# A change to a kernel

A Trainium2 kernel in raw Bass. Each change is traced through the code before it is run; then its result is given, and at the end why.

## The inputs

From the reference program:

~~~python
D_MODEL = 1024
BATCH = 1
SEQ = 256
DEPTH = 2
GRID_W = 64
N_EVEN = (DEPTH + 1) // 2
N_ODD = DEPTH // 2
D_FF = 4 * D_MODEL
NORM_EPS = 1e-6
SSD_HEAD_DIM = 64
SSD_WIDTH = D_MODEL
SSD_HEADS = SSD_WIDTH // SSD_HEAD_DIM
SSD_GROUPS = 2
SSD_STATE = 128
SSD_CONV = 5
SSD_CHUNK = 128
SSD_CONV_CH = SSD_WIDTH + 2 * SSD_GROUPS * SSD_STATE
NA_HEAD_DIM = 64
NA_WIDTH = D_MODEL
NA_HEADS = NA_WIDTH // NA_HEAD_DIM
NA_KH_MAX = 8
NA_KW = 16
AB_IN = SSD_WIDTH + SSD_CONV_CH + 2 * SSD_HEADS + 3 * NA_WIDTH
AB_MIX = SSD_WIDTH + NA_WIDTH
ML_HEADS = 8
ML_DV = 2 * D_MODEL // ML_HEADS
ML_DK = ML_DV // 2
ML_CHUNK = 128
ML_WIDTH = ML_HEADS * ML_DV
ML_QK = ML_HEADS * ML_DK
ML_IN = 2 * ML_QK + 2 * ML_WIDTH + 4 * ML_HEADS
_first_inputs = first_inputs
_narrow_inputs = first_inputs
MEM_LEN = 256
D_FF_2 = 2816
FFN_RES = 0.5
EPS = 1e-6
MIX_W = D_MODEL
CONV_W = D_MODEL // 4
CONV_LEN = 3
HG_HEAD_DIM = 64
HG_W = 3 * D_MODEL // 8
HG_HEADS = HG_W // HG_HEAD_DIM
CHUNK = 64
def setup_inputs(seed=0):
    out = dict(first_inputs(seed))
    for name, value in second_inputs(seed + 1).items():
        if name != "x":
            out[name + "_2"] = value
    return out
def setup_inputs(seed=0):
    import zlib
    import numpy as np
    out = dict(_drawn_inputs(seed))
    spreads = {}
    factors = {'ffn1_norm_2': 4.512,
     'conv_b_2': 5.649,
     'hgrn_lb_logits_2': 8.0,
     'hgrn_norm_2': 6.655,
     'rwkv_a0_2': 3.425,
     'rwkv_k_k_2': 8.0,
     'rwkv_ln_w_2': 8.0,
     'rwkv_ln_b_2': 8.0,
     'xattn_norm_2': 8.0,
     'mem_norm_2': 8.0,
     'ffn2_norm_2': 6.203,
     'final_norm_2': 2.806}
    for name, (base, spread) in spreads.items():
        noise = np.random.default_rng([zlib.crc32(name.encode()), seed]).standard_normal(out[name].shape)
        drawn = base * np.exp(spread * noise) if base else spread * noise
        out[name] = jnp.asarray(drawn.astype(out[name].dtype))
    for name, factor in factors.items():
        out[name] = (out[name] * factor).astype(out[name].dtype)
    return out
~~~

## The kernel

This version passes the check below. Parts that the changes do not touch are left out, as marked.

~~~python
import concourse.bass as bass
from concourse import mybir
F32 = mybir.dt.float32
I32 = mybir.dt.int32
ALU = mybir.AluOpType
ACT = mybir.ActivationFunctionType
AX = mybir.AxisListType
P = 128
L = 256
TB = L // P
D = 1024
DB = D // P
FF = 4 * D
NEG = -1.0e30
EPS = 1e-6
R = 4
SLOT = 4096
SSD_H, SSD_P = 16, 64
CONV_B = 12
NA_H, NA_D, GW, KH = 16, 64, 64, 4
ML_H, ML_DV = 8, 256
ADA_T = 6 * D // 512
ADA_0 = 4
POS_ZX = [4, 6, 8, 10, 12]
POS_DT = 14
POS_QK = [16, 18, 20, 21]
POS_V = [22, 23]
POS_AOUT = 36
POS_MLP = [40, 73]
POS_MQK = 56
POS_MG = POS_MQK + 4
POS_MVO = POS_MG + 1
POS_MOUT = POS_MVO + 8
POS_C = 89
C_TILES = 52
EV_ZX, EV_DT, EV_QK, EV_V = 0, 5, 6, 10
EV_MLP = [12, 33]
EV_MQK = 20
EV_MG = 24
EV_MVO = 25
EV_C = 41
O_F1, O_F1O, O_MIX, O_K, O_MO, O_V, O_Q, O_WO, O_F2, O_F2O = 0, 11, 17, 25, 27, 29, 31, 33, 35, 46
E_F1, E_MIX, E_K, E_V, E_Q, E_F2, C_EVS = 0, 11, 19, 21, 23, 25, 36
FB = 22
PACK = {}
# ... lines 46 to 49 left out
PACK_LB = 83
PACK_N = 89
LEVELS = (128, 64, 32, 16, 8, 4, 2, 1)
RW_C = 0.606531
HP = 3
PE_MARKS = [f"level{m}" for m in LEVELS[:-2]] + ["tokens"] + [f"level{m}" for m in LEVELS[-2:]] + \
# ... lines 56 to 61 left out
ACT_MARKS = ["lb_exp", "hg_exp", "hg_k", "hg_ln", "exp128", "exp64", "exp32", "hg_g", "att2_evac", "exp16", "exp8",
# ... lines 63 to 65 left out
DVE_MARKS = ["lb_arg", "hg_in", "hg_mix", "diff128", "diff64", "qk128", "diff32", "qk64", "diff16", "qk32",
# ... lines 67 to 72 left out
def loaded(pos):
    gated = lambda q: q >= POS_C and ((q - POS_C) % C_TILES < O_F1O or O_F2 <= (q - POS_C) % C_TILES < O_F2O)
    return 16 * sum(2 if gated(q) else 1 for q in range(pos % R, pos + 1, R))
def pos_ada(l, t):
    return 24 + t if l == 1 else t if t < ADA_0 else 2 * t - 3
def ada_on_vector(l, t):
    return t >= ADA_0 if l == 0 else t % 2 == 0
class Marks:
    def __init__(self, sem, names):
        self.sem, self.names, self.k = sem, list(names), 0
    def at(self, name, l):
        return l * len(self.names) + self.names.index(name) + 1
    def done(self, ins, name):
        assert self.names[self.k % len(self.names)] == name, (self.names[self.k % len(self.names)], name)
        self.k += 1
        ins.then_inc(self.sem, 1)
def build(nc, ctx, a, out):
    def sb(name, shape, dt=F32):
        return nc.alloc_sbuf_tensor(name, shape, dt)
    s = {}
    def sem(*names):
        for n in names:
            s[n] = nc.alloc_semaphore(n)
    sem("const", "packs", "pack_zero", "small", "x_in", "cols_T", "cols", "cond",
        "dve_chain", "act_chain", "pool_chain", "mod_in",
        "ada_ev", "ada_sum", "mod_rows", "mod_T", "coef", "gain_in", "gate_bc", "gate_done",
        "x_ready", "ssq", "y_ssq", "y_half", "xn_ready", "xn_T", "hT_act", "hT_dve",
        "ev_act", "ev_dve", "hid",
        "bias_mm", "bias_ev",
        "dt_ln", "U_ready", "U_T", "U_cols", "alog_e",
        "conv", "conv_silu", "z_silu", "X_T", "X_ev", "CB", "ss_arg", "ss_exp", "ss_M", "ss_y", "y_gated",
        "y_sq", "y_sum", "y_rs", "y_ssd",
        "na_s", "na_max", "na_exp", "na_p", "na_pT", "na_pT_ev", "na_o", "na_y",
        "gate_small", "perm", "g_IF", "g_neg", "g_ln", "g_rows2", "g_T", "g_cols", "head_gain",
        "o_sig", "o_gain", "ml_arg", "ml_S", "ml_exp", "ml_M", "ml_num", "ml_h", "ml_rs", "ml_y", "ml_yT",
        "ml_yT_act", "ml_yT_dve",
        "stored")
    sem("masks", "c_packs", "c_lowrank", "c_cols_T", "c_cols", "mem_in", "mem_ss", "mem_xn", "mem_T", "memT_act",
        "memT_dve", "final_in", "pe_mix", "act_mix", "dve_mix", "pool_mix", "xa_s", "xa_max", "xa_exp", "xa_p", "xa_pT",
        "xa_pT_act", "xa_pT_dve", "xa_o", "xa_y_act", "xa_y_dve", "out_ready")
    w_loaded = [nc.alloc_semaphore(f"w_loaded{i}") for i in range(R)]
    w_used = [nc.alloc_semaphore(f"w_used{i}") for i in range(R)]
# ... lines 115 to 119 left out
    gains = sb("gains", [P, 2, D])
    modrow = sb("modrow", [P, 3, 512])
    modpack = sb("modpack", [48, P])
    modT = sb("modT", [P, 2, 48])
    coef = sb("coef", [P, 2, 2, DB])
    cols = sb("cols", [P, 248])
    stat = sb("stat", [P, 16])
    ident = sb("ident", [P, P])
    ones = sb("ones", [P, P])
    tri = sb("tri", [P, 2, P])
# ... lines 130 to 135 left out
    ps = nc.alloc_psum_tensor("ps", [P, 8, 512], F32)
    def ring_k(slot, n):
        return ring[:, slot, 0:8 * n].rearrange("p (k n) -> p k n", n=n)
    def ring_o(slot, kb):
        return ring[:, slot, 0:kb * D].rearrange("p (k n) -> p k n", n=D)
# ... lines 141 to 146 left out
    ADA_BANK = [4, 2]
    relu = xn[:, :, :].rearrange("p b (u n) -> p (b u) n", u=2)
    X = xn[:, :, :]
# ... lines 150 to 160 left out
    C_ADAB, C_NG, C_CW, C_CB, C_SN, C_C = 0, 96, 160, 220, 232, 240
# ... lines 162 to 166 left out
    LV_MASK = {m: mk[:, i, :] for i, m in enumerate((1, 2, 4, 8, 16, 32, 64))}
# ... lines 168 to 235 left out
    def rounds(eng, n, body):
        full = n // R
        if full > 1:
            with eng.Fori(0, full) as i:
                for j in range(R):
                    body(j, i, i * R + j)
        rest = range(full * R if full > 1 else 0, n)
        for t in rest:
            body(t, 0, t)
# ... lines 245 to 247 left out
    def _(sp):
        def load(pos, i, dst, src, skip_wait=False):
            if pos >= R or not isinstance(i, int):
                sp.wait_ge(w_used[pos % R], pos // R + i)
            sp.dma_start(dst, src).then_inc(w_loaded[pos % R], 16)
        def cols_tiles(pos, n, w, c0=0):
            rounds(sp, n, lambda j, i, t: load(pos + j, i, ring_k((pos + j) % R, 512),
                                               w[:, :, bass.ds(t * 512 + c0, 512)]))
        def out_tiles(pos, n, w, kblocks=4):
            rounds(sp, n, lambda j, i, t: load(pos + j, i, ring_o((pos + j) % R, 4),
                                               w[:, bass.ds(t * 4, 4), :]))
        for t in range(R):
            load(t, 0, ring_k(t, 512), ada_w[0][:, :, t * 512:t * 512 + 512])
        def one_tile(pos, w, c0, n=512):
            load(pos, 0, ring_k(pos % R, n), w[:, :, c0:c0 + n])
        first = [(pos, w_in, 512 * t) for t, pos in enumerate(POS_ZX)] + [(POS_DT, w_in, 2560, 32)] + \
            [(pos, w_in, QKV0 + 512 * t) for t, pos in enumerate(POS_QK)] + \
            [(pos, w_in, QKV0 + 2048 + 512 * t) for t, pos in enumerate(POS_V)] + \
            [(pos_ada(0, t), ada_w[0], 512 * t) for t in range(ADA_0, ADA_T)]
        for tile in sorted(first, key=lambda f: f[0]):
            one_tile(*tile)
        cols_tiles(pos_ada(1, 0), ADA_T, ada_w[1])
        out_tiles(POS_AOUT, 4, w_outA)
        cols_tiles(POS_MLP[0], 8, w1[0])
# ... lines 272 to 278 left out
        def gated_tiles(pos, w):
            v = w.rearrange("(k p) (g n) -> p k g n", p=P, g=2)
            def one(j, i, t):
                sp.wait_ge(w_used[(pos + j) % R], (pos + j) // R + i)
                for g in range(2):
                    sp.dma_start(ring_k((pos + j) % R, 512)[:, :, 256 * g:256 * g + 256],
                                 v[:, :, g, bass.ds(t * 256, 256)]).then_inc(w_loaded[(pos + j) % R], 16)
            rounds(sp, FB // 2, one)
        def down_tiles(pos, w):
            out_tiles(pos, 5, w)
            load(pos + 5, 0, ring_o((pos + 5) % R, 2), w[:, 20:22, :])
# ... lines 290 to 307 left out
    def _(pool):
        chain = [0]
        def link(ins):
            chain[0] += 1
            ins.then_inc(s["pool_chain"], 1)
            pool.wait_ge(s["pool_chain"], chain[0])
        def keep(t, pattern, base, mult, fill, cmp=ALU.is_ge):
            link(pool.affine_select(out=t, in_=t, compare_op=cmp, fill=fill, base=base, pattern=pattern,
                                    channel_multiplier=mult))
        pool.memset(rpb_pack, 0.0).then_inc(s["pack_zero"], 1)
        pool.wait_ge(s["pack_zero"], 1)
        link(pool.memset(ident[:, :], 0.0))
        link(pool.memset(ones[:, :], 1.0))
        link(pool.memset(Urow[:, :], 0.0))
# ... lines 322 to 326 left out
        link(pool.memset(wmask, 0.0))
        keep(ident[:, :], [[-1, P]], 0, 1, 1.0, ALU.not_equal)
        keep(tri[:, 0, :], [[1, P]], 0, -1, NEG)
        keep(tri[:, 1, :], [[-1, P]], 0, 1, NEG)
        keep(dirs[:, 0:1], [[0, 1]], -16, 1, 1.0)
        keep(dirs[:, 1:2], [[0, 1]], -16, 1, 0.0)
        link(pool.memset(dirsB[:, 0:1], -1.0))
        link(pool.memset(dirsB[:, 1:2], 1.0))
        keep(dirsB[:, 0:1], [[0, 1]], -8, 1, 1.0)
        keep(dirsB[:, 1:2], [[0, 1]], -8, 1, 0.0)
        for half in range(2):
            keep(band[32 * half:32 * half + 31, :], [[1, 191]], -78 - 64 * half, 1, 1.0, ALU.not_equal)
        for half in range(2):
            v = wmask[64 * half:64 * half + 64, :]
            keep(v[:, 0:48], [[1, 48]], 8, -1, NEG)
            keep(v[:, 16:64], [[-1, 48]], 7 - 16, 1, NEG)
        pool.sem_inc(s["const"], 1)
        for l in range(2):
            for c in range(3):
                pool.wait_ge(s["ada_ev"], ADA_T * l + (4 if c == 0 and l == 0 else ADA_T))
                for q in range(4):
                    pool.dma_start(modpack[16 * c + 4 * q:16 * c + 4 * q + 4, :],
                                   modrow[32 * q:32 * q + 1, c, :].rearrange("o (r n) -> o r n", n=P))\
                        .then_inc(s["mod_rows"], 16)
        pool.wait_ge(s["x_ready"], 4)
        pool.memset(mv[:, :, :, 256:257], 1.0).then_inc(s["g_cols"], 1)
        pool.wait_ge(s["o_sig"], 1)
        pool.wait_ge(s["head_gain"], 16)
        for b in range(TB):
            ins = pool.tensor_tensor(mo[:, b, :], mo[:, b, :], xn[:, :, :].rearrange("p b n -> p (b n)"), ALU.mult)
        ins.then_inc(s["o_gain"], 1)
        pool.wait_ge(s["x_ready"], 6)
        for m, t in LV_MASK.items():
            v = t.rearrange("p (i u r) -> p i u r", u=2, r=m)
            link(pool.memset(t, 0.0))
# ... lines 362 to 380 left out
    def _(act):
        chain = [0]
        def link(ins):
            chain[0] += 1
            ins.then_inc(s["act_chain"], 1)
            act.wait_ge(s["act_chain"], chain[0])
        def rsqrt(dst, src, scale):
            link(act.activation(dst, src, ACT.Ln, bias=eps_c[0:dst.shape[0], :], scale=scale))
            return act.activation(dst, dst, ACT.Exp, scale=-0.5)
        def load_mod_bias(l):
            v = a["ada_b"][l].rearrange("(c q n) -> q c n", c=3, q=4)
            for q in range(4):
                act.dma_start(modrow[32 * q:32 * q + 1, :, :], v[q:q + 1]).then_inc(s["mod_in"], 16)
        act.dma_start(packs[0], a["ada_b"].rearrange("l (r n) -> (l r) n", n=P)).then_inc(s["packs"], 16)
        act.dma_start(packs[1][0:64], a["norm_g"].rearrange("l s (r n) -> (l s r) n", n=P)).then_inc(s["packs"], 16)
# ... lines 396 to 412 left out
        for i in range(2):
            act.dma_start(gains[:, i, :], a["norm_g"][0, 1 + 2 * i:2 + 2 * i, :].to_broadcast([P, D]))\
                .then_inc(s["gain_in"], 16)
        act.wait_ge(s["cols"], 1)
        act.activation(cT, cT, ACT.Silu).then_inc(s["cond"], 1)
        def table():
            link(act.activation(stat[:, 12:13], eps_c[:, :], ACT.Sqrt))
        def norm_stats(site, gated=None):
            table()
            for b in range(TB):
                if gated is not None:
                    if b == 0:
                        act.wait_ge(s["y_half"], site)
                    else:
                        act.wait_ge(w_used[gated % R], gated // R + 1)
                    link(act.activation(xn[:, b, :], ps[:, 2 * b:2 * b + 2, :], ACT.Square, accum_out=stat[:, 4 + b:5 + b]))
                    act.activation(stat[:, 6 + b:7 + b], stat[:, 4 + b:5 + b], ACT.Sqrt, bias=eps_c[:, :], scale=1.0 / D)\
                        .then_inc(s["y_ssq"], 1)
                if site == 0:
                    act.wait_ge(s["x_in"], 16)
                else:
                    act.wait_ge(s["x_ready"], 2 * site - 1 + b)
                link(act.activation(xn[:, b, :], x[:, b, :], ACT.Square, accum_out=stat[:, b:b + 1]))
                act.activation(stat[:, 2 + b:3 + b], stat[:, b:b + 1], ACT.Sqrt, bias=eps_c[:, :], scale=1.0 / D)\
                    .then_inc(s["ssq"], 1)
        def norm_out(site, A, B):
            for b in range(2):
                act.wait_ge(s["xn_T"], 4 * site + 2 * b + 1)
                for u in range(2):
                    k = 2 * b + u
                    ins = act.activation(hT[:, k, :], ps[:, 4 + b, u * L:(u + 1) * L], ACT.Identity,
                                         scale=A[:, k:k + 1], bias=B[:, k:k + 1] if B is not None else 0.0)
            ins.then_inc(s["hT_act"], 1)
        def tile_out(pos, ev, dst):
            act.wait_ge(w_used[pos % R], pos // R + 1)
            act.activation(dst, ps[:, 2 * (ev % 2), 0:512], ACT.Copy).then_inc(s["ev_act"], 1)
        def chan(t0, t):
            return pT[:, t0 + 4 * t:t0 + 4 * t + 2, :].rearrange("p b n -> p (b n)")
        norm_stats(0)
        act.wait_ge(s["coef"], 1)
        norm_out(0, coef[:, 0, 0, :], modT[:, 0, 0:8])
        for t in range(5):
            tile_out(POS_ZX[t], EV_ZX + t, chan(0, t))
        act.wait_ge(s["small"], 64)
        act.activation(small[0:32, 2:3], small[0:32, 1:2], ACT.Exp).then_inc(s["alog_e"], 1)
        act.wait_ge(w_used[POS_DT % R], POS_DT // R + 1)
        act.activation(dtw[:, 0, :], ps[0:32, 2 * (EV_DT % 2), 0:L], ACT.Identity, bias=small[0:32, 0:1])\
            .then_inc(s["ev_act"], 1)
        act.wait_ge(s["ev_dve"], EV_DT + 1)
        link(act.activation(dtw[:, 1, :], dtw[:, 1, :], ACT.Exp))
        act.activation(dtw[:, 1, :], dtw[:, 1, :], ACT.Ln, bias=1.0).then_inc(s["dt_ln"], 1)
        for t in range(4):
            tile_out(POS_QK[t], EV_QK + t, chan(20, t))
            if t > 0:
                act.wait_ge(s["conv"], t)
                act.activation(cvT[:, 4 * t - 4:4 * t, :], cvT[:, 4 * t - 4:4 * t, :], ACT.Silu)\
                    .then_inc(s["conv_silu"], 1)
        for t in range(2):
            tile_out(POS_V[t], EV_V + t, v_na[:, 0, 512 * t:512 * t + 512])
        act.wait_ge(s["ev_dve"], EV_ZX + 5)
        act.activation(pT[:, 0:8, :], pT[:, 0:8, :], ACT.Silu).then_inc(s["z_silu"], 1)
        for b in range(2):
            act.wait_ge(s["X_T"], b + 1)
            act.activation(X[:, 0, 512 * b:512 * b + 512], ps[:, 2 + b, :], ACT.Copy).then_inc(s["X_ev"], 1)
        act.wait_ge(s["mod_rows"], 192)
        act.wait_ge(s["gate_done"], 1)
        load_mod_bias(1)
        act.wait_ge(s["U_cols"], 1)
        for i in range(2 * SSD_H):
            h, d = i // 2, i % 2
            r = d * 16 + h
            n0 = L if d == 0 else P
            act.wait_ge(s["ss_arg"], i + 1)
            if i >= 2:
                act.wait_ge(s["ss_M"], i - 1)
            act.activation(ssE[:, i % 2, 0:n0], ps[:, i % 2, 0:n0], ACT.Exp, bias=Ucol[:, 0, 0, r:r + 1])
            act.activation(ssE[:, i % 2, n0:384], ps[:, i % 2, n0:384], ACT.Exp, bias=Ucol[:, 1, 0, r:r + 1])\
                .then_inc(s["ss_exp"], 1)
        act.wait_ge(s["y_gated"], 8)
        act.activation(cvT[:, 0:8, :], pT[:, 0:8, :], ACT.Square).then_inc(s["y_sq"], 1)
        act.wait_ge(s["y_sum"], 1)
        rsqrt(cvT[:, 8, :], ps[:, 4, 0:L], 1.0 / D).then_inc(s["y_rs"], 1)
        def na_probs(h):
            act.wait_ge(s["na_max"], h + 1)
            for b in range(TB):
                ins = act.activation(naS[:, h % 2, b * L:(b + 1) * L], naS[:, h % 2, b * L:(b + 1) * L], ACT.Exp,
                                     bias=naM[:, h % 2, b:b + 1], accum_out=naM[:, h % 2, 2 + b:3 + b])
            ins.then_inc(s["na_exp"], 1)
        def na_transposed(h):
            act.wait_ge(s["na_pT"], h + 1)
            if h >= 1:
                act.wait_ge(s["na_o"], h)
            act.activation(naPT[:, :, :], ps[:, 2 + h % 2, :], ACT.Copy).then_inc(s["na_pT_ev"], 1)
# ... lines 506 to 510 left out
        def mlp_out_act(l):
            def body(j, i, t):
                pos, ev = POS_MLP[l] + j, EV_MLP[l] + j
                act.wait_ge(w_used[pos % R], pos // R + 1 + i)
                act.activation(relu[:, j, :], ps[:, 2 * (ev % 2), :], ACT.Relu).then_inc(s["ev_act"], 1)
            rounds(act, 8, body)
        norm_stats(1, POS_AOUT + 3)
        act.wait_ge(s["coef"], 2)
        norm_out(1, coef[:, 0, 1, :], modT[:, 0, 24:32])
        mlp_out_act(0)
        norm_stats(2, POS_MLP[0] + 15)
        act.wait_ge(s["x_ready"], 4)
        for i in range(2):
            act.dma_start(gains[:, i, :], a["norm_g"][1, 1 + 2 * i:2 + 2 * i, :].to_broadcast([P, D]))\
                .then_inc(s["gain_in"], 16)
        act.dma_start(gate_bias[:, :], a["ml_gate_b"].rearrange("o g h -> (g h) o")).then_inc(s["gate_small"], 16)
        norm_out(2, coef[:, 1, 0, :], modT[:, 1, 0:8])
        act.wait_ge(s["hT_dve"], 3)
        act.dma_start(xn[:, :, :].rearrange("p b n -> p (b n)"), a["ml_head_norm"].to_broadcast([P, 2 * D]))\
# ... lines 530 to 553 left out
        def head_squares(h):
            act.wait_ge(s["ml_h"], 2 * h + 2)
            for b in range(TB):
                ins = act.activation(hid[:, 28 + 3 * b, :], mh[:, b, 256 * h:256 * h + 256], ACT.Square, accum_out=mstat[:, b, h:h + 1])
            link(ins)
        for i in range(2 * ML_H):
# ... lines 560 to 565 left out
            act.activation(mE[:, i % 2, n0:384], ps[:, i % 2, n0:384], ACT.Exp, bias=mcol[:, 1, 0, r:r + 1])\
                .then_inc(s["ml_exp"], 1)
            if i >= 5 and i % 2 == 1:
                head_squares((i - 5) // 2)
        head_squares(6)
# ... lines 571 to 585 left out
        def load_low_rank(l):
            act.dma_start(lowA[0:64], a["rwkv_w2_2"][l]).then_inc(s["c_lowrank"], 16)
            act.dma_start(lowA[64:128], a["rwkv_a2_2"][l]).then_inc(s["c_lowrank"], 16)
            act.dma_start(lowG, a["rwkv_g2_2"][l]).then_inc(s["c_lowrank"], 16)
        load_low_rank(0)
        mlp_out_act(1)
        def gated_out_act(ev0, pos0):
            def body(j, i, t):
                pos, ev = pos0 + j, ev0 + j
                act.wait_ge(w_used[pos % R], pos // R + 1 + i)
                act.activation(relu[:, j % 4, :], ps[:, 2 * (ev % 2), :], ACT.Silu).then_inc(s["ev_act"], 1)
            rounds(act, FB // 2, body)
        def mixer_act(l, p0, e0):
            mark = marks["act"].done
            DV, PV = (lambda n: at["dve"](n, l)), (lambda n: at["pe"](n, l))
            act.wait_ge(s["dve_mix"], DV("lb_arg"))
            mark(act.activation(lbc[:, 1:3, :], lbc[:, 1:3, :], ACT.Exp), "lb_exp")
            def proj_out(t):
                tile_out(p0 + O_MIX + t, e0 + E_MIX + t, flat(cpT[:, 4 * t:4 * t + 2, :]))
            def decay(n):
                m, v = LEVELS[n], (hgD, hgC)[n % 2]
                act.wait_ge(s["dve_mix"], DV(f"diff{m}"))
                mark(act.activation(v, v, ACT.Exp), f"exp{m}")
# ... lines 609 to 762 left out
    def _(pe):
        def weights(pos, i=0):
            pe.wait_ge(w_loaded[pos % R], loaded(pos) + i * (loaded(pos) - loaded(pos - R)) if pos >= R else 16)
        def banks_free(ev, i=0, per=0):
            if ev >= 2 or not isinstance(i, int):
                pe.wait_ge(s["ev_act"], ev - 1 + i * R)
                pe.wait_ge(s["ev_dve"], ev - 1 + i * R)
        def channel_tile(pos, ev, i=0, src=hT, between=None):
            weights(pos, i)
            banks_free(ev, i)
            w = ring_k(pos % R, 512)
            for m in range(4):
                o = ps[:, 2 * (ev % 2) + m // 2, (m % 2) * L:(m % 2 + 1) * L]
                for k in range(DB):
                    last = pe.matmul(o, w[:, k, m * P:(m + 1) * P], src[:, k, :], start=(k == 0), stop=(k == DB - 1))
                if m == 1 and between is not None:
                    between()
            last.then_inc(w_used[pos % R], 1)
        def token_tile(pos, ev, i=0, src=hT, bank=None):
            weights(pos, i)
            if bank is None:
                banks_free(ev, i)
                bank = 2 * (ev % 2)
            w = ring_k(pos % R, 512)
            for b in range(TB):
                for k in range(DB):
                    last = pe.matmul(ps[:, bank + b, :], src[:, k, b * P:(b + 1) * P], w[:, k, :],
                                     start=(k == 0), stop=(k == DB - 1))
            last.then_inc(w_used[pos % R], 1)
        def out_product(pos, n_k, src, ready):
            tiles = (n_k + 3) // 4
            for t in range(tiles):
# ... lines 795 to 797 left out
                for b in range(TB):
                    for kb in range(min(4, n_k - 4 * t)):
                        k = 4 * t + kb
                        for c in range(2):
                            last = pe.matmul(ps[:, 2 * b + c, :], src[:, k, b * P:(b + 1) * P],
                                             w[:, kb, c * 512:(c + 1) * 512], start=(k == 0), stop=(k == n_k - 1))
                    if t == tiles - 1 and b == 0:
                        last.then_inc(s["y_half"], 1)
                last.then_inc(w_used[(pos + t) % R], 1)
        def norm_transposes(site, first=None):
            for b in range(TB):
                pe.wait_ge(s["xn_ready"], 2 * site + b + 1)
                for bank in (0, 2, 1, 3):
                    if first is not None and b == 0:
                        first(bank)
                    for u in range(2):
                        k = 2 * bank + u
                        last = pe.transpose(ps[:, 4 + bank, u * L + b * P:u * L + (b + 1) * P],
                                            xn[:, b, k * P:(k + 1) * P], ident[:, :])
                    if b == 1:
                        last.then_inc(s["xn_T"], 1)
        def hT_ready(site):
            pe.wait_ge(s["hT_act"], site + 1)
            pe.wait_ge(s["hT_dve"], site + 1)
        def ada_tile(l, t):
            pos, n = pos_ada(l, t), 12 * l + t
            if n >= 2:
                pe.wait_ge(s["ada_ev"], n - 1)
            q = 32 * (t % 4)
            o = ps[q:q + 1, ADA_BANK[l] + n % 2, :]
            if ada_on_vector(l, t):
                pe.wait_ge(w_used[pos % R], pos // R + 1)
                pe.matmul(o, ones[:, 0:1], ada_acc[n % 4 // 2 if l else n % 2], start=True, stop=True)\
                    .then_inc(s["ada_sum"], 1)
            else:
                weights(pos)
                w = ring_k(pos % R, 512)
                for k in range(DB):
                    last = pe.matmul(o, cT[:, k:k + 1], w[:, k, :], start=(k == 0), stop=(k == DB - 1))
                last.then_inc(w_used[pos % R], 1)
        def mod_columns(l, n=48):
            pe.wait_ge(s["mod_rows"], 16 * (12 * l + n // 4))
            pe.transpose(ps[:, 4, 0:n], modpack[0:n, :], ident[0:n, 0:n]).then_inc(s["mod_T"], 1)
        def gate_rows(l):
            for i, t in enumerate((4, 5, 10, 11)):
                q, c = 32 * (t % 4), t // 4
                last = pe.matmul(ps[:, i, :], ones[q:q + 1, :], modrow[q:q + 1, c, :], start=True, stop=True)
            last.then_inc(s["gate_bc"], 1)
        def bias_group(g):
            if g >= 2:
                pe.wait_ge(s["bias_ev"], g - 1)
            for u in range(4):
                kc = 4 * g + u
                last = pe.matmul(ps[:, 6 + g % 2, 96 * u:96 * u + 96], band[:, 63 - kc:191 - kc], rpbT,
                                 start=True, stop=True)
            last.then_inc(s["bias_mm"], 1)
        pe.wait_ge(s["const"], 1)
        pe.wait_ge(s["packs"], 16 * (6 + 2 * NA_H))
        o = 0
        for pk in packs:
            n = pk.shape[0]
            pe.transpose(ps[:, 4, o:o + n], pk, ident[0:n, 0:n])
            o += n
        pe.transpose(ps[0:64, 5, 0:96], rpb_pack, ident[0:96, 0:96]).then_inc(s["cols_T"], 1)
        pe.wait_ge(s["cols"], 2)
        pe.wait_ge(s["cond"], 1)
        for g in range(4):
            bias_group(g)
        for t in range(ADA_0):
            ada_tile(0, t)
            bias_group(4 + t)
        mod_columns(0, 16)
        pe.wait_ge(s["coef"], 1)
        norm_transposes(0)
        hT_ready(0)
        for t in range(5):
            channel_tile(POS_ZX[t], EV_ZX + t)
            if t >= 1:
                ada_tile(0, 3 + t)
            if t < 4:
                bias_group(8 + 2 * t)
                bias_group(9 + 2 * t)
        weights(POS_DT)
        banks_free(EV_DT)
        w = ring_k(POS_DT % R, 32)
        for k in range(DB):
            last = pe.matmul(ps[0:32, 2 * (EV_DT % 2), 0:L], w[:, k, :], hT[:, k, :], start=(k == 0), stop=(k == DB - 1))
        last.then_inc(w_used[POS_DT % R], 1)
        ada_tile(0, 8)
        for t in range(4):
# ... lines 888 to 893 left out
        pe.wait_ge(s["ev_dve"], EV_V + 2)
        pe.wait_ge(s["ada_ev"], ADA_T)
        gate_rows(0)
        pe.wait_ge(s["conv_silu"], 3)
# ... lines 898 to 902 left out
        last.then_inc(s["CB"], 1)
        pe.wait_ge(s["gate_done"], 1)
        for b in range(TB):
            for c in range(2):
                for u in range(4):
                    last = pe.transpose(ps[:, (2 + c) if b == 0 else c, u * P:(u + 1) * P],
                                        cvT[:, 4 * c + u, b * P:(b + 1) * P], ident[:, :])
                last.then_inc(s["X_T"], 1)
        pe.wait_ge(s["U_ready"], 2)
        for b in range(TB):
            pe.transpose(ps[:, 5, 64 * b:64 * b + 32], Urow[0:32, b * P:(b + 1) * P], ident[0:32, 0:32])
            last = pe.transpose(ps[:, 5, 64 * b + 32:64 * b + 64], dtw[:, 2, b * P:(b + 1) * P], ident[0:32, 0:32])
        last.then_inc(s["U_T"], 1)
        pe.wait_ge(s["X_ev"], 4)
        mod_columns(0)
        pe.wait_ge(s["coef"], 2)
        def decay_arg(i):
            h, d = i // 2, i % 2
            if i >= 2:
                pe.wait_ge(s["ss_exp"], i - 1)
            sel = ident[:, d * 16 + h:d * 16 + h + 1].to_broadcast([P, P])
            o = ps[:, i % 2, :]
            if d == 0:
                pe.matmul(o[:, 0:L], sel, Urow[:, :], start=True, stop=False, skip_group_check=True)
                pe.matmul(o[:, L:384], sel, Urow[:, P:L], start=False, stop=False, skip_group_check=True)
            else:
                pe.matmul(o[:, 0:P], sel, Urow[:, 0:P], start=True, stop=False, skip_group_check=True)
                pe.matmul(o[:, P:384], sel, Urow[:, :], start=False, stop=False, skip_group_check=True)
            pe.matmul(o[:, 0:P], ident[:, :], tri[:, d, :], start=False, stop=False, skip_group_check=True)
            pe.matmul(o[:, L:384], ident[:, :], tri[:, d, :], start=False, stop=True, skip_group_check=True)\
                .then_inc(s["ss_arg"], 1)
        def ssd_y(i):
            h, d = i // 2, i % 2
            pe.wait_ge(s["ss_M"], i + 1)
            if i % 4 == 0 and i >= 8:
                pe.wait_ge(s["y_gated"], i // 4 - 1)
            rows = slice(64 * (h % 2), 64 * (h % 2) + 64)
# ... lines 940 to 951 left out
        for i in range(2 * SSD_H + 1):
            if i < 2 * SSD_H:
                decay_arg(i)
            if i >= 1:
                ssd_y(i - 1)
            if i < 32 and i % 8 in (1, 4, 6):
                ada_tile(1, t1)
                t1 += 1
# ... lines 960 to 963 left out
        pe.wait_ge(s["y_rs"], 1)
        pe.wait_ge(s["ada_ev"], 24)
        def na_scores(h):
            if h >= 2:
                pe.wait_ge(s["na_max"], h - 1)
            rows = slice(64 * (h % 2), 64 * (h % 2) + 64)
            for b in range(TB):
                last = pe.matmul(ps[:, h % 2, b * L:(b + 1) * L], pT[rows, 20 + h // 2, b * P:(b + 1) * P],
                                 pT[rows, 28 + h // 2, :], start=(b == 0), stop=(b == 1), skip_group_check=True)
            last.then_inc(s["na_s"], 1)
        def na_transposes(h):
            pe.wait_ge(s["na_p"], h + 1)
            if h >= 2:
                pe.wait_ge(s["na_pT_ev"], h - 1)
            for c in range(2):
                for b in range(TB):
                    last = pe.transpose(ps[:, 2 + h % 2, c * L + b * P:c * L + (b + 1) * P],
                                        naS[:, h % 2, b * L + c * P:b * L + (c + 1) * P], ident[:, :])
            last.then_inc(s["na_pT"], 1)
        def na_out(h):
            pe.wait_ge(s["na_pT_ev"], h + 1)
            if h % 2 == 0 and h >= 4:
                pe.wait_ge(s["na_y"], h // 2 - 1)
            rows = slice(64 * (h % 2), 64 * (h % 2) + 64)
            for c in range(2):
                last = pe.matmul(ps[rows, 4 + (h // 2) % 2, 0:L], v_na[:, c, 64 * h:64 * h + 64], naPT[:, c, :],
                                 start=(c == 0), stop=(c == 1))
            last.then_inc(s["na_o"], 1)
# ... lines 992 to 1002 left out
        def mlp(l, site):
            norm_transposes(site)
            hT_ready(site)
            rounds(pe, 8, lambda j, i, t: channel_tile(POS_MLP[l] + j, EV_MLP[l] + j, i))
            pe.wait_ge(s["ev_act"], EV_MLP[l] + 8)
            pe.wait_ge(s["ev_dve"], EV_MLP[l] + 8)
            def ready(t):
                pe.wait_ge(s["hid"], 8 * l + t + 1)
            out_product(POS_MLP[l] + 8, 32, hid, ready)
# ... lines 1012 to 1015 left out
        hT_ready(2)
        pe.wait_ge(s["gate_done"], 2)
        for t in range(4):
            channel_tile(POS_MQK + t, EV_MQK + t)
# ... lines 1020 to 1056 left out
        def ml_scores(h):
            if h >= 2:
                pe.wait_ge(s["ml_M"], 2 * h - 2)
            for b in range(TB):
                last = pe.matmul(ps[:, 2 + h % 2, b * L:(b + 1) * L], mkT[:, h, b * P:(b + 1) * P], mqT[:, h, :],
                                 start=(b == 0), stop=(b == 1), skip_group_check=True)
            last.then_inc(s["ml_S"], 1)
# ... lines 1064 to 1100 left out
        def gated_ffn(pos, ev):
            rounds(pe, FB // 2, lambda j, i, t: channel_tile(pos + j, ev + j, i))
            pe.wait_ge(s["ev_act"], ev + FB // 2)
            pe.wait_ge(s["ev_dve"], ev + FB // 2)
            out_product(pos + FB // 2, FB, hid, lambda t: None)
        def mats(bank, lhsT, rhs, name):
            for n in range(4 * HP):
                i = 6 * (n % 2) + n // 2
                o = ps[:, bank + i // 3, (i % 3) * P:(i % 3 + 1) * P]
                last = pe.matmul(o, lhsT(i), rhs(i), start=True, stop=True)
            marks["pe"].done(last, name)
        def half_mats(bank, h, lhsT, rhs, name):
            for i in range(6 * h, 6 * h + 6):
                o = ps[:, bank + i // 3, (i % 3) * P:(i % 3 + 1) * P]
                last = pe.matmul(o, lhsT(i), rhs(i), start=True, stop=True)
            marks["pe"].done(last, name)
        def head(v):
            return lambda i: v[64 * (i // 6):64 * (i // 6) + 64, i % 6 // 2, (i % 2) * P:(i % 2 + 1) * P]
        def head_sums(col, src, name):
            for j in range(HP):
                last = pe.matmul(psf[:, col + j * L:col + (j + 1) * L], blk, src[:, j, :], start=True, stop=True)
            marks["pe"].done(last, name)
        def memory_transposes(l, first, bank):
            if l == 0:
                pe.wait_ge(s["mem_xn"], 1)
            for i in range(2):
                for u in range(2):
                    k = 2 * (first + i) + u
                    for b in range(TB):
                        last = pe.transpose(ps[:, bank + i, u * L + b * P:u * L + (b + 1) * P],
                                            memn[:, b, k * P:(k + 1) * P], ident[:, :])
                last.then_inc(s["mem_T"], 1)
        def mixer_pe(l, p0, e0):
            mark = marks["pe"].done
            AV, DV = (lambda n: at["act"](n, l)), (lambda n: at["dve"](n, l))
# ... lines 1136 to 1229 left out
            X, XT, N, NT = e(iX), e(iXT), e(iN), e(iNT)
# ... lines 1231 to 1299 left out
        def attention_pe(l, p0, e0):
            for t in range(2):
                token_tile(p0 + O_V + t, e0 + E_V + t, src=memT, bank=4 + 2 * t)
            def bank_free(bank):
                pe.wait_ge(s["ev_act"], e0 + E_V + 1 + bank // 2)
                pe.wait_ge(s["ev_dve"], e0 + E_V + 1 + bank // 2)
            norm_transposes(6 + 4 * l, bank_free)
            hT_ready(6 + 4 * l)
# ... lines 1308 to 1317 left out
            for h in range(4):
                pe.wait_ge(s["xa_p"], 4 * l + h + 1)
                for c in range(2):
                    for b in range(TB):
                        last = pe.transpose(ps[:, h, c * L + b * P:c * L + (b + 1) * P], xP[:, h, b, c * P:(c + 1) * P],
                                            ident[:, :])
                last.then_inc(s["xa_pT"], 1)
            for h in range(4):
# ... lines 1326 to 1336 left out
        for l in range(2):
            p0, e0 = POS_C + C_TILES * l, EV_C + C_EVS * l
            norm_transposes(4 + 4 * l)
            pe.wait_ge(s["x_ready"], 8 + 8 * l)
            pe.transpose(ps[:, 0, 0:PACK_N], packC[l], ident[0:PACK_N, 0:PACK_N]).then_inc(s["c_cols_T"], 1)
            hT_ready(4 + 4 * l)
            pe.wait_ge(s["c_cols"], l + 1)
# ... lines 1344 to 1352 left out
    def _(dve):
        chain = [0]
        def link(ins):
            chain[0] += 1
            ins.then_inc(s["dve_chain"], 1)
            dve.wait_ge(s["dve_chain"], chain[0])
        def tile_out(pos, ev, dst):
            dve.wait_ge(w_used[pos % R], pos // R + 1)
            dve.tensor_copy(dst, ps[:, 2 * (ev % 2) + 1, 0:512]).then_inc(s["ev_dve"], 1)
        def chan(t0, t):
            return pT[:, t0 + 4 * t + 2:t0 + 4 * t + 4, :].rearrange("p b n -> p (b n)")
        def ada_acc_tile(l, t):
            pos, n = pos_ada(l, t), 12 * l + t
            acc = ada_acc[n % 4 // 2 if l else n % 2]
            dve.wait_ge(w_loaded[pos % R], loaded(pos))
            if n >= ADA_0 + 2:
                dve.wait_ge(s["ada_sum"], t - ADA_0 - 1 if l == 0 else ADA_T - ADA_0 - 1 + t // 2)
            w = ring_k(pos % R, 512)
            link(dve.tensor_scalar(acc, w[:, 0, :], cT[:, 0:1], None, ALU.mult))
            for k in range(1, DB):
                ins = dve.scalar_tensor_tensor(acc, w[:, k, :], cT[:, k:k + 1], acc, ALU.mult, ALU.add)
                if k < DB - 1:
                    link(ins)
            ins.then_inc(w_used[pos % R], 1)
        def ada_out(l, t):
            pos, n = pos_ada(l, t), 12 * l + t
            q = 32 * (t % 4)
            if ada_on_vector(l, t):
                dve.wait_ge(s["ada_sum"], t - ADA_0 + 1 if l == 0 else ADA_T - ADA_0 + 1 + t // 2)
            else:
                dve.wait_ge(w_used[pos % R], pos // R + 1)
            if t == 0:
                dve.wait_ge(s["mod_in"], 64 * (l + 1))
            r = modrow[q:q + 1, t // 4, :]
            dve.tensor_tensor(r, ps[q:q + 1, ADA_BANK[l] + n % 2, :], r, ALU.add).then_inc(s["ada_ev"], 1)
        def bias_out(g):
            dve.wait_ge(s["bias_mm"], g + 1)
            dve.tensor_tensor(biasf[:, :, :].rearrange("p h (x c) -> p (h x) c", x=6)[:, :, 4 * g:4 * g + 4],
                              ps[:, 6 + g % 2, 0:384].rearrange("p (c y) -> p y c", c=4),
                              wmask[:, 4 * g:4 * g + 4].unsqueeze(1).to_broadcast([P, 96, 4]),
                              ALU.add).then_inc(s["bias_ev"], 1)
        def mod_coefs(l, first, norms):
            dve.wait_ge(s["mod_T"], l + 1 + (first > 0 or l > 0))
            last = 16 if norms == (0,) else 48
            link(dve.tensor_copy(modT[:, l, first:last], ps[:, 4, first:last]))
            for n in norms:
                g = cols[:, C_NG + 32 * l + 16 * n:C_NG + 32 * l + 16 * n + 8]
                ins = dve.scalar_tensor_tensor(coef[:, l, n, :], modT[:, l, 24 * n + 8:24 * n + 16], 1.0, g,
                                               ALU.add, ALU.mult)
            ins.then_inc(s["coef"], 1)
        def gate_gains(l):
            dve.wait_ge(s["gate_bc"], l + 1)
            dve.wait_ge(s["gain_in"], 32 * (l + 1))
            for i in range(4):
                g = gains[:, i // 2, (i % 2) * 512:(i % 2) * 512 + 512]
                ins = dve.tensor_tensor(g, ps[:, i, :], g, ALU.mult)
            ins.then_inc(s["gate_done"], 1)
        def normalise(site, b):
            dve.wait_ge(s["ssq"], 2 * site + b + 1)
            link(dve.reciprocal(stat[:, 2 + b:3 + b], stat[:, 2 + b:3 + b]))
            dve.tensor_scalar(xn[:, b, :], x[:, b, :], stat[:, 2 + b:3 + b], None, ALU.mult).then_inc(s["xn_ready"], 1)
        def gated_site(site, pos, g):
            for b in range(TB):
                dve.wait_ge(s["y_ssq"], 2 * (site - 1) + b + 1)
                link(dve.reciprocal(stat[:, 6 + b:7 + b], stat[:, 6 + b:7 + b]))
                link(dve.scalar_tensor_tensor(xn[:, b, :], ps[:, 2 * b:2 * b + 2, :].rearrange("p c n -> p (c n)"),
                                              stat[:, 6 + b:7 + b], gains[:, g, :], ALU.mult, ALU.mult))
                dve.tensor_tensor(x[:, b, :], x[:, b, :], xn[:, b, :], ALU.add).then_inc(s["x_ready"], 1)
                normalise(site, b)
        def norm_out(site, A, B):
            for b in range(2, 4):
                dve.wait_ge(s["xn_T"], 4 * site + 2 * (b - 2) + 2)
                for u in range(2):
                    k = 2 * b + u
                    o, i = hT[:, k, :], ps[:, 4 + b, u * L:(u + 1) * L]
                    if B is None:
                        ins = dve.tensor_scalar(o, i, A[:, k:k + 1], None, ALU.mult)
                    else:
                        ins = dve.tensor_scalar(o, i, A[:, k:k + 1], B[:, k:k + 1], ALU.mult, ALU.add)
            ins.then_inc(s["hT_dve"], 1)
        dve.wait_ge(s["cols_T"], 1)
        dve.tensor_copy(cols[:, 0:248], ps[:, 4, 0:248]).then_inc(s["cols"], 1)
        dve.tensor_copy(rpbT, ps[0:64, 5, 0:96]).then_inc(s["cols"], 1)
        for g in range(4):
            bias_out(g)
        for t in range(ADA_0):
            ada_out(0, t)
            bias_out(4 + t)
        for b in range(TB):
            normalise(0, b)
        mod_coefs(0, 0, (0,))
        norm_out(0, coef[:, 0, 0, :], modT[:, 0, 0:8])
        for t in range(5):
            ada_acc_tile(0, 4 + t)
            tile_out(POS_ZX[t], EV_ZX + t, chan(0, t))
            if t >= 1:
                ada_out(0, 3 + t)
            if t < 4:
                bias_out(8 + 2 * t)
                bias_out(9 + 2 * t)
        dve.wait_ge(s["alog_e"], 1)
        dve.tensor_scalar(small[0:32, 2:3], small[0:32, 2:3], -1.0, None, ALU.mult)
        dve.wait_ge(s["ev_act"], EV_DT + 1)
        dve.scalar_tensor_tensor(dtw[:, 1, :], dtw[:, 0, :], -1.0, dtw[:, 0, :], ALU.mult, ALU.min)\
            .then_inc(s["ev_dve"], 1)
        ada_acc_tile(0, 9)
        ada_out(0, 8)
        def conv_block(j):
            u, o = pT[:, 8 + j, :], cvT[:, j, :]
            tap = lambda d: cols[:, C_CW + 12 * d + j:C_CW + 12 * d + j + 1]
            link(dve.tensor_scalar(o, u, tap(2), cols[:, C_CB + j:C_CB + j + 1], ALU.mult, ALU.add))
            for d in (0, 1, 3, 4):
                k = d - 2
                lo, hi = max(0, -k), L - max(0, k)
                ins = dve.scalar_tensor_tensor(o[:, lo:hi], u[:, lo + k:hi + k], tap(d), o[:, lo:hi], ALU.mult, ALU.add)
                if d < 4:
                    link(ins)
            return ins
# ... lines 1471 to 1505 left out
        for i in range(2 * SSD_H):
# ... lines 1507 to 1517 left out
            if i % 8 in (1, 4, 6):
                if t1 == 0:
                    ada_acc_tile(1, 0)
                ada_out(1, t1)
                if t1 % 2 == 1 and t1 < 11:
                    ada_acc_tile(1, t1 + 1)
                t1 += 1
# ... lines 1525 to 1535 left out
        def na_bias(h):
            dve.wait_ge(s["na_s"], h + 1)
            if h >= 2:
                dve.wait_ge(s["na_pT"], h - 1)
            for b in range(TB):
                x0 = 64 * (2 - 2 * b)
                ins = dve.scalar_tensor_tensor(naS[:, h % 2, b * L:(b + 1) * L], ps[:, h % 2, b * L:(b + 1) * L],
                                               NA_D ** -0.5, biasf[:, h, x0:x0 + L], ALU.mult, ALU.add)
            link(ins)
            dve.tensor_reduce(naM[:, h % 2, 0:2], naS[:, h % 2, :].rearrange("p (b n) -> p b n", b=2), AX.X, ALU.max,
                              negate=True).then_inc(s["na_max"], 1)
        def na_normalise(h):
            dve.wait_ge(s["na_exp"], h + 1)
            link(dve.reciprocal(naM[:, h % 2, 2:4], naM[:, h % 2, 2:4]))
            for b in range(TB):
                v = naS[:, h % 2, b * L:(b + 1) * L]
                ins = dve.tensor_scalar(v, v, naM[:, h % 2, 2 + b:3 + b], None, ALU.mult)
            ins.then_inc(s["na_p"], 1)
        def na_pair(j):
            dve.wait_ge(s["na_o"], 2 * j + 2)
            dve.tensor_copy(hid[:, 8 + j, :], ps[:, 4 + j % 2, 0:L]).then_inc(s["na_y"], 1)
# ... lines 1557 to 1564 left out
        def mlp_out_dve(l):
            def body(j, i, t):
                pos, ev = POS_MLP[l] + j, EV_MLP[l] + j
                dve.wait_ge(w_used[pos % R], pos // R + 1 + i)
                half = [hid[:, bass.ds(t * 4 + 2 * u, 2), :].rearrange("p b n -> p (b n)") for u in range(2)]
                dve.tensor_scalar(half[1], ps[:, 2 * (ev % 2) + 1, :], 0.0, None, ALU.max).then_inc(s["ev_dve"], 1)
                dve.wait_ge(s["ev_act"], EV_MLP[l] + 1 + t)
                dve.tensor_tensor(half[0], relu[:, j, :], relu[:, j, :], ALU.mult)
                dve.wait_ge(s["ev_dve"], EV_MLP[l] + 1 + t)
                dve.tensor_tensor(half[1], half[1], half[1], ALU.mult).then_inc(s["hid"], 1)
            rounds(dve, 8, body)
# ... lines 1576 to 1583 left out
        for w in range(2):
            for d in range(2):
                c = 16 * d + 8 * w
                dve.tensor_copy(perm[:, w, 8 * d:8 * d + 8], ident[0:32, c:c + 8]).then_inc(s["perm"], 1)
        dve.wait_ge(s["ev_act"], EV_MG + 1)
        dve.wait_ge(s["ev_dve"], EV_MG)
# ... lines 1590 to 1616 left out
        def ml_weights(i):
            h, d = i // 2, i % 2
            n0, t0 = (L, P) if d == 0 else (P, 0)
            dve.wait_ge(s["ml_exp"], i + 1)
            if d == 0:
                dve.wait_ge(s["ml_S"], h + 1)
            if i >= 2:
                dve.wait_ge(s["ml_num"], i - 1)
            e, m, sc = mE[:, i % 2, :], mM[:, i % 2, :], ps[:, 2 + h % 2, :]
            dve.scalar_tensor_tensor(m[:, 0:n0], sc[:, 0:n0], P ** -0.5, e[:, 0:n0], ALU.mult, ALU.mult)
            dve.scalar_tensor_tensor(m[:, n0:384], sc[:, L + t0:2 * L], P ** -0.5, e[:, n0:384], ALU.mult, ALU.mult)\
                .then_inc(s["ml_M"], 1)
# ... lines 1629 to 1667 left out
        def gated_out_dve(ev0):
            def body(j, i, t):
                ev = ev0 + j
                dve.wait_ge(s["ev_act"], ev + 1 + i * R)
                dve.tensor_tensor(hid[:, bass.ds(t * 2, 2), :].rearrange("p b n -> p (b n)"), relu[:, j % 4, :],
                                  ps[:, 2 * (ev % 2) + 1, :], ALU.mult).then_inc(s["ev_dve"], 1)
            rounds(dve, FB // 2, body)
# ... lines 1675 to 1694 left out
        def mixer_dve(l, p0, e0):
# ... lines 1696 to 1701 left out
            def proj_out(t):
                tile_out(p0 + O_MIX + t, e0 + E_MIX + t, lin(cpT[:, 4 * t + 2:4 * t + 4, :]))
# ... lines 1704 to 1760 left out
            E = (hgD, hgC)
            halves = lambda v, m: lin(v).rearrange("p (i u r) -> p i u r", u=2, r=m)
            def diff(n):
                m = LEVELS[n]
                b, o = halves(hgB, m), halves(E[n % 2], m)
                if n >= 2:
                    dve.wait_ge(s["dve_mix"], own(f"qk{LEVELS[n - 2]}"))
                mid = b[:, :, 0, m - 1:m].to_broadcast([P, HP * L // (2 * m), m])
                dve.tensor_tensor(o[:, :, 1, :], b[:, :, 1, :], mid, ALU.subtract)
                mark(dve.tensor_tensor(o[:, :, 0, :], mid, b[:, :, 0, :], ALU.subtract), f"diff{m}")
            def att(m, bank):
                dve.wait_ge(s["pe_mix"], PV(f"level{m}"))
                if m < 64:
                    dve.wait_ge(s["dve_mix"], own(f"att{2 * m or 1}"))
                mask = LV_MASK[m] if m else ident[:, :]
                mark(dve.copy_predicated(four(hgAtt), every(i32(mask)), mats(bank)), f"att{m}")
            diff(0)
            def operands(n):
                m = LEVELS[n]
                if n >= 2:
                    dve.wait_ge(s["pe_mix"], PV(f"level{LEVELS[n - 2]}"))
                dve.wait_ge(s["act_mix"], AV(f"exp{m}"))
                e = halves(E[n % 2], m)
                dve.tensor_tensor(halves(hgQ[n % 2], m)[:, :, 1, :], halves(qT, m)[:, :, 1, :], e[:, :, 1, :], ALU.mult)
                mark(dve.tensor_tensor(halves(hgK[n % 2], m)[:, :, 0, :], halves(kT, m)[:, :, 0, :], e[:, :, 0, :],
                                       ALU.mult), f"qk{m}")
# ... lines 1787 to 1974 left out
def kernel(**inputs):
# ... lines 1976 to 1981 left out
    for name in inputs:
        v = np.ascontiguousarray(inputs[name])
        arrays["in_" + name] = v
        aps[name] = nc.dram_tensor("in_" + name, v.shape, mybir.dt.from_np(v.dtype), kind="ExternalInput").ap()
    out = nc.dram_tensor("out_x", (1, L, D), F32, kind="ExternalOutput").ap()
# ... lines 1987 to 1991 left out
~~~

## The check

Each version is built for the chip and then run in the instruction-level simulator with its race detector on. The run must end, and the outputs must be finite and agree with the reference within bounds. A version can fail by a data race, a semaphore race, a deadlock, NaN or inf, wrong values, a read of memory that it has not written, or a refusal by the build. The simulator fills memory that was never written with NaN and refuses most reads of bytes that still belong to an earlier tile. The race detector takes semaphore waits and drains, with what follows from them, as order. Queue order serves between TensorE's matmuls and transposes, except in the row-tile case below; on another engine it does not order a compute instruction's write after an earlier compute instruction's read, whatever the distance. It also counts as data races, when nothing orders them, two engines on one PSUM bank and 32-partition quadrant, reads included; two matmuls from different row tiles of one tiling mode into one bank and quadrant; and two Pool instructions in which different Q7 cores both read or both write the same 16 partitions, the cores being counted from each operand's start partition. A wait on an engine's compute instruction covers its earlier compute instructions. Most reads of SBUF or PSUM bytes last written under another tensor's name are refused, padding included.

## Change 1, to the kernel above

~~~diff
--- before.py
+++ after.py
@@ -342,8 +342,8 @@
             keep(v[:, 16:64], [[-1, 48]], 7 - 16, 1, NEG)
         pool.sem_inc(s["const"], 1)
         for l in range(2):
-            for c in range(3):
-                pool.wait_ge(s["ada_ev"], ADA_T * l + (4 if c == 0 and l == 0 else ADA_T))
+            pool.wait_ge(s["ada_ev"], ADA_T * (l + 1))
+            for c in range(1 - l, 3):
                 for q in range(4):
                     pool.dma_start(modpack[16 * c + 4 * q:16 * c + 4 * q + 4, :],
                                    modrow[32 * q:32 * q + 1, c, :].rearrange("o (r n) -> o r n", n=P))\
@@ -449,6 +449,10 @@
         def chan(t0, t):
             return pT[:, t0 + 4 * t:t0 + 4 * t + 2, :].rearrange("p b n -> p (b n)")
         norm_stats(0)
+        act.wait_ge(s["ada_ev"], ADA_0)
+        for q in range(4):
+            act.dma_start(modpack[4 * q:4 * q + 4, :], modrow[32 * q:32 * q + 1, 0, :].rearrange("o (r n) -> o r n", n=P))\
+                .then_inc(s["mod_rows"], 16)
         act.wait_ge(s["coef"], 1)
         norm_out(0, coef[:, 0, 0, :], modT[:, 0, 0:8])
         for t in range(5):
@@ -835,9 +839,9 @@
                 for k in range(DB):
                     last = pe.matmul(o, cT[:, k:k + 1], w[:, k, :], start=(k == 0), stop=(k == DB - 1))
                 last.then_inc(w_used[pos % R], 1)
-        def mod_columns(l, n=48):
+        def mod_columns(l, n=48, bank=4):
             pe.wait_ge(s["mod_rows"], 16 * (12 * l + n // 4))
-            pe.transpose(ps[:, 4, 0:n], modpack[0:n, :], ident[0:n, 0:n]).then_inc(s["mod_T"], 1)
+            pe.transpose(ps[:, bank, 0:n], modpack[0:n, :], ident[0:n, 0:n]).then_inc(s["mod_T"], 1)
         def gate_rows(l):
             for i, t in enumerate((4, 5, 10, 11)):
                 q, c = 32 * (t % 4), t // 4
@@ -866,9 +870,8 @@
         for t in range(ADA_0):
             ada_tile(0, t)
             bias_group(4 + t)
-        mod_columns(0, 16)
-        pe.wait_ge(s["coef"], 1)
         norm_transposes(0)
+        mod_columns(0, 16, 0)
         hT_ready(0)
         for t in range(5):
             channel_tile(POS_ZX[t], EV_ZX + t)
@@ -1394,7 +1397,7 @@
         def mod_coefs(l, first, norms):
             dve.wait_ge(s["mod_T"], l + 1 + (first > 0 or l > 0))
             last = 16 if norms == (0,) else 48
-            link(dve.tensor_copy(modT[:, l, first:last], ps[:, 4, first:last]))
+            link(dve.tensor_copy(modT[:, l, first:last], ps[:, 4 if last == 48 else 0, first:last]))
             for n in norms:
                 g = cols[:, C_NG + 32 * l + 16 * n:C_NG + 32 * l + 16 * n + 8]
                 ins = dve.scalar_tensor_tensor(coef[:, l, n, :], modT[:, l, 24 * n + 8:24 * n + 16], 1.0, g,
~~~

### Trace

1. The hunks in order.
   - Pool: for each `l`, one wait `ada_ev >= ADA_T*(l+1)`, then `c in range(1-l, 3)`. This touches `modpack`, `modrow`, `mod_rows`.
   - Act: after `norm_stats(0)`, a wait `ada_ev >= 4` and four DMAs into `modpack[0:16]`, each adding 16 to `mod_rows`.
   - PE: `mod_columns` gains `bank=4`.
   - PE prologue: `mod_columns(0, 16)` and the wait on `coef` go. `norm_transposes(0)` comes first, then `mod_columns(0, 16, 0)`, which writes PSUM bank 0.
   - DVE: `mod_coefs` reads bank 0 when `last` is 16, else bank 4.

2. Increments of `mod_rows`. ADA_T = 6*1024/512 = 12. Pool at l=0 waits for 12, then c = 1, 2 gives 8 DMAs (128). At l=1 it waits for 24, then c = 0, 1, 2 gives 12 DMAs (192). Act adds 4 DMAs (64). The total is 384, as before. The waits are 16*4 = 64 for `mod_columns(0, 16)`, 192 for `mod_columns(0)` and for act, and 16*(12+12) = 384 for l=1 if that call uses the default n. The counts match: 64 from act, 64+128 = 192, 192+192 = 384.

3. Can Pool increments help to meet the 64? Pool's first DMA needs `ada_ev` 12. The fifth `ada_ev` needs `ada_out(0, 4)`, which waits on `ada_sum`, which PE raises in `ada_tile(0, 4)`. PE issues that at t=1 of the ZX loop, behind its own wait in `mod_columns(0, 16, 0)`. So every Pool increment follows that wait, and only act's four DMAs can reach 64. The full sum of four DMAs is waited for, so the Trainium skill's DMA page warning about intermediate values on a shared semaphore does not bite.

4. Can l=1 increments meet the waits at 192? Pool's l=1 DMAs need `ada_ev` 24. `ada_out(1, 0)` waits `mod_in >= 128`, which comes from `load_mod_bias(1)`, issued after act's `mod_rows >= 192`. PE's `ada_tile(1, ...)` calls stand after `mod_columns(0)` too. Both waits are passed before any such increment.

5. Source and destination of act's DMAs. For q = 0..3 they read `modrow[32q, 0, :]` as [1, 4, 128] and write `modpack[4q:4q+4, :]`, the same shapes Pool used at c=0. Those rows are written by `ada_out(0, 0..3)`, since q = 32*(t % 4) and t//4 = 0. `ada_ev >= 4` covers all four. It is a plain F32 copy with no transpose and no cast, legal from the act queue. The mod bias reaches `modrow` before `ada_out` through `mod_in >= 64`.

6. Can act's wait on `ada_ev` block something it needs itself? `load_mod_bias(0)` lies in the lines left out. The kernel before the change already waited on `coef` right after `norm_stats(0)`, and `coef` depends on `ada_ev` 4 and therefore on `mod_in` 64. No line stood between the two, so the bias load precedes `norm_stats(0)`. `cond` is raised before `norm_stats(0)` too. The `ssq` increments, which DVE's `normalise` needs, come out of `norm_stats(0)` ahead of the new wait. DVE reaches the fourth `ada_out` before `normalise`, without needing act's `ssq`. No cycle there.

7. The PE order and deadlock. PE runs ada tiles 0..3 with bias groups 4..7, then `norm_transposes(0)`, which waits `xn_ready` 1 and 2. DVE issues `normalise(0, 0)` and `normalise(0, 1)` before `mod_coefs`, so these do not depend on `mod_T`. PE then waits `mod_rows >= 64`, supplied by act after `ada_ev` 4. `mod_T` becomes 1, `mod_coefs` waits for exactly 0+1+0 = 1, `coef` becomes 1, and act and DVE run `norm_out`; PE's `hT_ready(0)` follows. The chain ends.

8. The removed `coef` wait used to guard banks 4 to 7 before the transposes. What guards them now? `norm_transposes` writes banks 4, 6, 5, 7. Earlier readers are DVE only in the printed code: the copies of `cols` (bank 4) and `rpbT` (bank 5), `ada_out(0, 0..3)` (banks 4, 5, 4, 5) and `bias_out(0..7)` (banks 6 and 7). All precede `normalise(0, 0)` on DVE, whose `xn_ready` increment PE waits for before its first transpose. A wait on an engine's compute instruction covers its earlier compute instructions, so those reads are over.

9. Would bank 4 still be overwritten under the old mod columns? No: they now go to bank 0 and `mod_coefs(0, 0, (0,))` reads bank 0, as `last` = 16. For the other printed form, `last` = 48 selects bank 4 and `mod_columns(0)` writes bank 4 by default. Writer and reader agree in both cases.

10. Bank 0 before and after. No printed use comes before: packs use 4 and 5, bias groups 6 and 7, ada tiles 4 and 5, and `norm_stats(0)` has `gated=None`, so it reads no PSUM. DVE reads it after `mod_T`. The next writer is `channel_tile(POS_ZX[0], 0)` into banks 0 and 1, where `banks_free(0)` waits for nothing. Is there a bank conflict with the `mod_coefs` copy? PE passes `hT_ready(0)` first, and `hT_dve` is raised at the end of DVE's `norm_out`, after the linked copy. That line orders the write. The Trainium skill's PSUM page asks for guarding by bank and quadrant; this wait does so.

11. While `mod_coefs` reads bank 0, PE stands at `hT_ready`, and act waits on `coef` before reading 4 and 5. Act's `xn_T` waits 1 and 3 match the third and first positions of order (0, 2, 1, 3) as 1 = bank 4 and 3 = bank 5; DVE's 2 and 4 match banks 6 and 7. Unchanged.

12. Reuse of `modpack` and `modrow`. `load_mod_bias(1)` overwrites `modrow` c=0 only after `mod_rows >= 192`, which includes act's completed DMAs. Pool's l=1 writes to `modpack[0:16]` follow `ada_ev` 24, and so follow PE's `mod_columns(0)` read and the earlier DMA writes PE had waited for. Pool's c=1, 2 writes go to rows 16..47, away from the first read of rows 0..15.

13. Later dependence on PE's lost wait: `gate_rows`, `bias_group(8)` in bank 6 and `ada_tile(0, 4)` in bank 4 all come after `hT_ready(0)`, which is later than `coef` on both engines. `modT` and `coef` for act's `norm_out` are still covered by act's own `coef` wait. One semaphore now counts DMAs from both act and Pool; the Trainium skill says to dedicate one semaphore and wait for multiples of 16, and both uses stay on `mod_rows` alone with ordered groups.

14. Weighing. No fault was met. The riskiest new access is the bank 0 transpose with the DVE read before `channel_tile` rewrites it; `hT_ready(0)` closes that. The transposes into banks 4 to 7 are closed by `pe.wait_ge(s["xn_ready"], 2 * site + b + 1)`. The values should be those of the earlier version, so a pass is forecast, with a small remainder for two issuing queues on one semaphore.

Verdict before the run: it passes the check (chance of passing: 91 in 100).

### Result

The version failed with a data race.

~~~text
RaceCondition: Single-core race (core 0)
READ(coef) without proper synchronization with prior op WRITE(coef) which is DVE instruction #20, but this READ is only synchronized with DVE instructions through #19.
Prior Instruction I-8771 : DVE TensorScalarPtr wait:S[dve_chain]>=3 out=[dt.float32@coef_set:[[32, 128], [1, 8]]] in=[dt.float32@modT_set+8:[[96, 128], [1, 8]], 1, dt.float32@cols_set+96:[[248, 128], [1, 8]]] op0=AluOpType.add reverse0=False op1=AluOpType.mult reverse1=False apply_transpose=False is_tensor_scalar_addr=False is_scalar_tensor_tensor=True is_tensor_tensor_scan=False negate_second_output=False  update:S[coef]++1
Current Instruction I-8773 : DVE TensorScalarPtr wait:S[xn_T]>=2 out=[dt.float32@hT_set+1024:[[2048, 128], [1, 256]]] in=[dt.float32@ps_set+3072:[[4096, 128], [1, 256]], dt.float32@coef_set+4:[[32, 128], [1, 1]], dt.float32@modT_set+4:[[96, 128], [1, 1]]] op0=AluOpType.mult reverse0=False op1=AluOpType.add reverse1=False apply_transpose=False is_tensor_scalar_addr=False is_scalar_tensor_tensor=False is_tensor_tensor_scan=False negate_second_output=False 
~~~

## Trying a fix

The message pairs two DVE instructions. I-8771, DVE #20, writes `coef` in `mod_coefs(0, 0, (0,))` and raises `coef`. I-8773 is `norm_out` at k = 4, reading `coef_set+4` behind `xn_T` >= 2. DVE is synchronized only through #19, the linked copy into `modT`, third on `dve_chain` after two reciprocals. PE formerly waited for `coef` before `norm_transposes(0)`, so `xn_T` carried the write's completion back to DVE. The change removes that `pe.wait_ge(s["coef"], 1)`; `xn_T` now follows only `xn_ready`. Step 13 checked only act's own wait. A repair must make DVE wait for its unlinked `coef` write. A wait between the two prologue calls does this without holding PE back. PE's later `coef` >= 2 wait is untouched.

~~~diff
--- before.py
+++ after.py
@@ -1445,4 +1445,5 @@
             normalise(0, b)
         mod_coefs(0, 0, (0,))
+        dve.wait_ge(s["coef"], 1)
         norm_out(0, coef[:, 0, 0, :], modT[:, 0, 0:8])
         for t in range(5):
~~~

The instruction carrying the first `coef` increment is the write itself, so the wait orders all four DVE reads after it. It adds no cycle, because the increment needs nothing later on DVE, and the second increment is issued after the wait. No count changes. Bank 0 stays guarded by `hT_dve`, and `modT` by its link. The remaining risk is another order that PE's removed wait supplied to lines left out. Chance of passing: 92 in 100.

The patched version stopped with an error in the simulator.

~~~text
RuntimeError: Attempt to update semaphore #114 mod_rows in software dma but it must start at 0 and instead its value is 64
~~~

### A second try, on top of the first

The missing DVE wait no longer shows; a fault it hid now does. The message says a software DMA updates `mod_rows` when it must start at 0 but stands at 64. Pool's queue is the software path. Act's four new DMAs add 4 * 16 = 64, and PE must see that 64 before Pool's first DMA can become ready, so Pool always finds 64. The change moved these DMAs to act but kept their semaphore; steps 2 and 13 accepted the sharing. Act needs its own semaphore. Pool's totals then become 8 * 16 = 128 and 128 + 192 = 320, so each `mod_rows` wait must drop by 64: act's 192 to 128, and `mod_columns` by four DMAs. The early `mod_columns`, alone on bank 0, waits for the new semaphore.

~~~diff
--- before.py
+++ after.py
@@ -96,5 +96,5 @@
     sem("const", "packs", "pack_zero", "small", "x_in", "cols_T", "cols", "cond",
         "dve_chain", "act_chain", "pool_chain", "mod_in",
-        "ada_ev", "ada_sum", "mod_rows", "mod_T", "coef", "gain_in", "gate_bc", "gate_done",
+        "ada_ev", "ada_sum", "mod_rows", "mod_first", "mod_T", "coef", "gain_in", "gate_bc", "gate_done",
         "x_ready", "ssq", "y_ssq", "y_half", "xn_ready", "xn_T", "hT_act", "hT_dve",
         "ev_act", "ev_dve", "hid",
@@ -453,5 +453,5 @@
         for q in range(4):
             act.dma_start(modpack[4 * q:4 * q + 4, :], modrow[32 * q:32 * q + 1, 0, :].rearrange("o (r n) -> o r n", n=P))\
-                .then_inc(s["mod_rows"], 16)
+                .then_inc(s["mod_first"], 16)
         act.wait_ge(s["coef"], 1)
         norm_out(0, coef[:, 0, 0, :], modT[:, 0, 0:8])
@@ -479,5 +479,5 @@
             act.wait_ge(s["X_T"], b + 1)
             act.activation(X[:, 0, 512 * b:512 * b + 512], ps[:, 2 + b, :], ACT.Copy).then_inc(s["X_ev"], 1)
-        act.wait_ge(s["mod_rows"], 192)
+        act.wait_ge(s["mod_rows"], 128)
         act.wait_ge(s["gate_done"], 1)
         load_mod_bias(1)
@@ -841,5 +841,8 @@
                 last.then_inc(w_used[pos % R], 1)
         def mod_columns(l, n=48, bank=4):
-            pe.wait_ge(s["mod_rows"], 16 * (12 * l + n // 4))
+            if bank == 0:
+                pe.wait_ge(s["mod_first"], 64)
+            else:
+                pe.wait_ge(s["mod_rows"], 16 * (12 * l + n // 4 - 4))
             pe.transpose(ps[:, bank, 0:n], modpack[0:n, :], ident[0:n, 0:n]).then_inc(s["mod_T"], 1)
         def gate_rows(l):
~~~

Only Pool now updates `mod_rows`, so its first DMA finds 0. PE passes `mod_first` >= 64 before it can raise the sums behind `ada_ev` 12, so act's DMAs stay ordered before the later rewrites of `modrow` and `modpack`. Layer 1's DMAs still follow both waits for 128. The risks are a `mod_rows` wait among lines left out that keeps the old total and would deadlock, and room for one more semaphore; both look small. Chance of passing: 88 in 100.

The patched version passed the check.

The run confirms the DVE wait and the split semaphore together; it was not made on a chip, and no run tested the hunks of the second patch singly. Both faults are cured, act's early DMAs and bank 0 are kept, and one more semaphore is spent. No left-out wait needed the old total. "`xn_T` now follows only `xn_ready`" is too narrow: PE had also waited on `ada_ev` and `bias_ev`, though neither follows `coef`.

## Why change 1 failed

On DVE, a read of what an earlier instruction of the same engine wrote needs a wait or a drain that covers the write. The message reports that none did, and the Trainium skill's Vector engine page agrees. PE's wait on `coef` before `norm_transposes(0)` had supplied it through `xn_T`.

A chip would likely be harmed: that page measured a [P,1] scalar read stale by the next DVE op. Here `xn_T` is already met, no DVE compute op is printed between, and both start at partition 0, so its held rule does not separate them. This exact pair was not run on a chip.

The second rule is the other half of the advice that step 13 quotes: a DMA semaphore must be 0 at its first DMA use, which the simulator checks for Pool's software DMAs. Before the change, the printed lines let Pool alone raise `mod_rows`, so its first DMA found it at zero.

The trace in hindsight. Step 8 took the removed `coef` wait only as a guard for banks 4 to 7. Step 13 then asked who covers the coefficients and answered for one reader: "`modT` and `coef` for act's `norm_out` are still covered by act's own `coef` wait." DVE's `norm_out` reads columns k = 4 to 7 of the same `coef` slice, where act's reads 0 to 3, and was never asked about. Step 7's "`coef` becomes 1, and act and DVE run `norm_out`" assumed that queue order on DVE makes the write visible. Following `xn_T` back through PE would have led to the deleted line.

The `mod_rows` counts of step 2, 64, 192 and 384, recount correctly, but a right total was not enough. Step 3 had itself shown that every Pool increment follows PE's wait for 64, which means that Pool's first DMA meets a semaphore already raised. Step 13 accepted the sharing because the groups were ordered; that order is what makes the starting value wrong. Step 14's "No fault was met" falls with these. The patched version keeps the early DMAs and counts them apart.

Step 11's "third and first positions" is swapped, without effect on the outcome: in the order (0, 2, 1, 3), wait 1 matches the first position and wait 3 the third.

To carry over. When a wait is removed from one engine, list every later wait that inherited order through it, including waits on the engine that produced the value. A DVE op that reads what an earlier DVE op wrote, as a tensor or as a scalar, needs a wait or a drain that covers that write. When DMAs move to another issuing engine, check the semaphore's value at the other engine's first DMA as well as its totals.
